# A change to a kernel

A Trainium2 kernel in Tile. Each change is traced through the code before it is run; then its result is given, and at the end why.

## The inputs

From the reference program:

~~~python
D_MODEL = 2048
BATCH = 1
SEQ = 128
DEPTH = 2
DEC_BATCH = 1
DEC_SEQ = 128
PAST_LEN = 128
GRID_W = 64
CHUNK = 128
QBLOCK = 128
A_WIDTH = 1024
A_GROUPS = 8
A_GDIM = A_WIDTH // A_GROUPS
NA_HEADS = 16
NA_HEAD_DIM = 64
NA_WIDTH = NA_HEADS * NA_HEAD_DIM
NA_KH_MAX = 8
NA_KW = 16
D_FF = 4 * D_MODEL
ROPE_THETA = 10000.0
EPS = 1e-6
N_MOD = 6
IN_COLS = 2 * A_WIDTH + 3 * NA_WIDTH + 2 * D_MODEL
SPLITS = [int(s) for s in np.cumsum([A_WIDTH, A_WIDTH, NA_WIDTH, NA_WIDTH, NA_WIDTH, D_MODEL])]
kernel_name = 'hybrid_gmlp_natten_prefix_diffusion_step'
_first_inputs = setup_inputs
_narrow_inputs = setup_inputs
~~~

The reference program's inputs, by name, type and shape:

~~~text
x_prompt: float32 [1, 128, 2048]
x_sample: float32 [1, 128, 2048]
cache_ctx_k: float32 [1, 2, 16, 128, 64]
cache_ctx_v: float32 [1, 2, 16, 128, 64]
c: float32 [1, 2048]
c_ctx: float32 [2048]
w_mod: float32 [2, 2048, 12288]
b_mod: float32 [2, 12288]
g_pre_mix: float32 [2, 2048]
g_post_mix: float32 [2, 2048]
g_pre_ffn: float32 [2, 2048]
g_post_ffn: float32 [2, 2048]
w_in: float32 [2, 2048, 9216]
sgu_ln_g: float32 [2, 1024]
sgu_ln_b: float32 [2, 1024]
sgu_w: float32 [2, 8, 128, 128]
sgu_b: float32 [2, 8, 128]
na_rpb: float32 [2, 16, 15, 31]
w_pa: float32 [2, 1024, 2048]
w_pb: float32 [2, 1024, 2048]
w_out: float32 [2, 2048, 2048]
w_ff1: float32 [2, 2048, 8192]
w_ff2: float32 [2, 8192, 2048]
~~~

## The kernel

This version passes the check below. Parts that the changes do not touch are left out, as marked.

~~~python
import numpy as np
import concourse.bass as bass
import concourse.tile as tile
from concourse import mybir
from concourse.masks import make_identity
F32 = mybir.dt.float32
BF16 = mybir.dt.bfloat16
F32R = mybir.dt.float32r
U8 = mybir.dt.uint8
AF = mybir.ActivationFunctionType
OP = mybir.AluOpType
AX = mybir.AxisListType
D = 2048
T = 256
DEPTH = 2
EPS = 1e-6
NEG = -3.0e38
RAW_BUFS = 6
MOD_BUFS = 4
SPLIT_BUFS = 4
U4_BUFS = 25
S2_BUFS = 5
LEAD = 7
START_MODS = [2, 2, 4, 4, 2, 2, 0]
MOD_QUADS = [(0, m, q) for q in range(4) for m in (1, 0)] + [
    (l, m, q) for l in range(DEPTH) for m in (1, 0, 2, 4, 3, 5) if l or m > 1 for q in range(4)]
BG_LIMIT = 5.0
MOD_LIMIT = 1.75
START_SPLIT = 3
ENDS = [20, 35, 44, 48]
PE_QUADS = set(range(16)) | {20, 21, 35, 36, 44, 45}
FIN_LAG = 6
MOD_AGE = 4
PACE = [0.75, 0.7, 0.85, 0.7]
S_WAIT = 24
S_STEP = 4
X_STEPS = [[(0, 4)], [(0, 4)], [(0, 4)], [(0, 2), (2, 4)]]
HOLD = 1
H_FIRST = 5
H_STEPS = [0, 0, 0, 0, 0, 0, 0, 0]
FILLS = [2, 2, 2, 2, 0, 0, 2, 2, 2]
MOD_ON_PE = [n in PE_QUADS for n in range(48)]
SWAP16 = [i ^ 16 for i in range(32)]
class Job:
    __slots__ = ("src", "raw", "group", "kh", "parts", "mod", "after")
    def __init__(self, src, group=None, kh=0, mod=None):
        self.src, self.group, self.kh, self.mod = src, group, kh, mod
        self.raw = self.parts = None
        self.after = 0
class Group:
    __slots__ = ("nk", "tok", "rhs", "post", "ps", "part", "acc")
    def __init__(self, nk, rhs, post, tok=False):
        self.nk, self.rhs, self.post, self.tok = nk, rhs, post, tok
        self.ps = self.acc = None
        self.part = False
def _metered(load, key, fn, fixed, per_k):
    def call(out, *a, **k):
        n = 1
        for d in out.shape[1:]:
            n *= d
        load[key] += fixed + per_k * n / 1000.0
        return fn(out, *a, **k)
    return call
class _Meter:
    def __init__(self, load, eng):
        self.load, self.eng = load, eng
    def __getattr__(self, name):
        fast = name in ("tensor_scalar", "tensor_copy")
        return _metered(self.load, "dve", getattr(self.eng, name), 0.08, 0.55 if fast else 1.05)
def body(tc, io):
    nc = tc.nc
    pools = [
        tc.tile_pool(name="const", bufs=1),
        tc.tile_pool(name="raw", bufs=RAW_BUFS),
        tc.tile_pool(name="mraw", bufs=MOD_BUFS),
        tc.tile_pool(name="spl", bufs=SPLIT_BUFS),
        tc.tile_pool(name="u4", bufs=U4_BUFS),
        tc.tile_pool(name="s2", bufs=S2_BUFS),
        tc.tile_pool(name="tiny", bufs=12),
        tc.tile_pool(name="psm", bufs=2, space=bass.MemoryType.PSUM),
        tc.tile_pool(name="psa", bufs=4, space=bass.MemoryType.PSUM),
        tc.tile_pool(name="psd", bufs=1, space=bass.MemoryType.DRAM),
    ]
    cst, rawp, mrawp, splp, u4p, s2p, tinyp, psm, psa, psd = [p.__enter__() for p in pools]
    ms = tc.manual_schedule()
    ms.__enter__()
    def u4(dt=F32):
        return u4p.tile([128, 1024], dt, tag="u4", name="u4")
    def s2(dt=F32):
        return s2p.tile([128, 512], dt, tag="s2", name="s2")
    def tiny(n):
        return tinyp.tile([128, 16], F32, tag="tiny", name="tiny")[:, :n]
    def aux():
        return psa.tile([128, 512], F32, tag="aux", name="aux")
    def v4(t, n=4):
        return t.rearrange("p (b t) -> p b t", b=n)
    def f(t):
        return t.bitcast(F32)
    load = dict(dve=0.0, act=0.0)
    act = _metered(load, "act", nc.scalar.activation, 0.2, 0.83)
    dve = _Meter(load, nc.vector)
    tt = dve.tensor_tensor
    X = {}
    def load_x(src):
        for c in range(4):
            X[c] = v4(u4())
            nc.sync.dma_start(X[c], src[:, 4 * c:4 * c + 4, :])
    cT = cst.tile([128, 16, 2], F32, name="cT")
    nc.sync.dma_start(cT, io["cT"])
    bmod = cst.tile([128, DEPTH, 6, 16], F32, name="bmod")
    nc.sync.dma_start(bmod, io["bmod"])
    gv = cst.tile([128, DEPTH, 4, 16], F32, name="gv")
    nc.sync.dma_start(gv, io["gv"])
    ropec = cst.tile([128, 2, 128], F32, name="ropec")
    nc.sync.dma_start(ropec, io["rope"])
    cmask = cst.tile([128, 128], U8, name="cmask")
    cmf = u4()[:, :128]
    nc.sync.dma_start(cmf, io["cmask"])
    nc.vector.tensor_copy(cmask, cmf)
    ident = cst.tile([128, 128], F32, name="ident")
    make_identity(nc, ident)
    ones = cst.tile([128, 128], F32, name="ones")
    dve.memset(ones, 1.0)
    epsb = cst.tile([128, 1], F32, name="epsb")
    dve.memset(epsb, EPS)
    neg = cst.tile([128, 1], F32, name="neg")
    dve.memset(neg, NEG)
    load_x(io["xT"])
    csw = cst.tile([128, 16, 32], F32, name="csw")
    dve.memset(csw, 0.0)
    act(csw[:, :, 0:2], cT, AF.Silu)
    c2 = u4()[:, :32]
    nc.sync.dma_start(c2, io["c2"].rearrange("g (p f) -> (g p) f", f=32))
    act(c2, c2, AF.Silu)
    sd = psd.tile([2, D], F32, name="sd")
    nc.sync.dma_start(sd.rearrange("g (p f) -> (g p) f", f=32), c2)
    mv = cst.tile([128, DEPTH, 6, 16, 2], F32, name="mv")
    sbc = cst.tile([128, 2, D], F32, name="sbc")
    junk = cst.tile([128, 1024], BF16, name="junk")
    def mat(l, m, kt, g):
        return mv[:, l, m, kt, g:g + 1]
    def derive(l, m, k0, nk):
        d = mv[:, l, m, k0:k0 + nk, :]
        if m in (1, 4):
            g = gv[:, l, 0 if m == 1 else 2, k0:k0 + nk]
            dve.scalar_tensor_tensor(d, d, 1.0, g[:, :, None].to_broadcast([128, nk, 2]), op0=OP.add, op1=OP.mult)
        elif m in (2, 5):
            g = gv[:, l, 1 if m == 2 else 3, k0:k0 + nk]
            tt(d, d, g[:, :, None].to_broadcast([128, nk, 2]), op=OP.mult)
    def mod_dot(job):
        l, m, q, k = job.mod
        if k == 0:
            modacc[l, m] = tiny(16).rearrange("p (k h g) -> p k h g", k=4, h=2)
        part = modacc[l, m]
# ... lines 155 to 164 left out
    bg, bgm = [], []
    def pump(queue):
        if queue:
            try:
                next(queue[0])
            except StopIteration:
                queue.pop(0)
    def drain(queue):
        while queue:
            pump(queue)
    def mod_fin(l, m, q, accs_ps):
        accs = s2()
        act(accs, accs_ps, AF.Copy)
        for _ in range(FIN_LAG):
            yield
        o = aux()
        for b in range(4):
            nc.tensor.transpose(o[:, b * 128:(b + 1) * 128], accs[:, b * 128:(b + 1) * 128], ident)
        yield
        d = mv[:, l, m, 4 * q:4 * q + 4, :]
        bm = bmod[:, l, m, 4 * q:4 * q + 4, None].to_broadcast([128, 4, 2])
        dve.tensor_reduce(d, o.rearrange("p (b i r) -> p b r i", b=4, i=4)[:, :, 0:2, :], axis=AX.X, op=OP.add)
        tt(d, d, bm, op=OP.add)
        derive(l, m, 4 * q, 4)
    def mod_mm(job):
        l, m, q, k = job.mod
        if k == 0:
            modacc[l, m] = aux()
        p = modacc[l, m]
        r = v4(job.raw, 2)
        for i in range(2):
            c = (2 * k + i) % 4
            nc.tensor.matmul(p[32 * c:32 * c + 32, :], csw[:, 2 * k + i, :], r[:, i, :],
                             start=k < 2, stop=k > 5, skip_group_check=True, tile_position=(0, 32 * c))
        if k == 7:
            bgm.append(mod_fin(l, m, q, p))
    def mod_jobs(n):
        l, m, q = MOD_QUADS[n]
        return [Job(io["wm"][8 * n + k], mod=(l, m, q, k)) for k in range(8)]
    def hi_lo(t, hi=None, lo=None):
        hi = u4(F32R) if hi is None else hi
        lo = u4(F32R) if lo is None else lo
        act(hi, t, AF.Copy)
        tt(lo, t, f(hi), op=OP.subtract)
        return hi, lo
    def ones_sum(o, t, first, last):
        n = t.shape[1]
        for b in range(n):
            nc.tensor.matmul(o[:, :T], ones, t[:, b, :], start=first and b == 0, stop=last and b == n - 1)
    def rms_cols(src):
        r = tiny(2)
        act(r, src, AF.Sqrt, bias=epsb, scale=1.0 / D)
        dve.reciprocal(r, r)
        return r
    def spread(r):
        o = aux()
        for g in range(2):
            nc.tensor.transpose(o[:, 128 * g:128 * g + 128], r[:, g:g + 1].to_broadcast([128, 128]), ident)
        return o
    def rms_diag(o):
        d = tiny(2)
        for g in range(2):
            dve.scalar_tensor_tensor(junk[:, :128], o[:, 128 * g:128 * g + 128], 1.0, ident, op0=OP.mult, op1=OP.mult,
                                     accum_out=d[:, g:g + 1])
        return rms_cols(d)
    def fold(acc, sq, first):
        s = v4(sq)
        tt(s[:, 0:2, :], s[:, 0:2, :], s[:, 2:4, :], op=OP.add)
        if first:
            tt(acc, s[:, 0, :], s[:, 1, :], op=OP.add)
        else:
            tt(s[:, 0, :], s[:, 0, :], s[:, 1, :], op=OP.add)
            tt(acc, acc, s[:, 0, :], op=OP.add)
    def make_h(hs, chunks, r2, l, ma, mb, steps):
        for _ in h_steps(hs, chunks, r2, l, ma, mb, steps):
            pass
    def h_steps(hs, chunks, r2, l, ma, mb, steps):
        todo = []
        def finish():
            t, hi, lo, s = todo.pop(0)
            tt(lo[:, s], t[:, s], f(hi[:, s]), op=OP.subtract)
        for c in chunks:
            t, hi, lo = u4(), u4(F32R), u4(F32R)
            tv = v4(t)
            b0 = 0
            for n in steps if c == 0 or len(chunks) == 1 else (4,):
                s = slice(b0 * T, (b0 + n) * T)
                tt(tv[:, b0:b0 + n, :], X[c][:, b0:b0 + n, :], r2[:, None, :T].to_broadcast([128, n, T]), op=OP.mult)
                for b in range(b0, b0 + n):
                    for g in range(2):
                        w = tv[:, b, 128 * g:128 * g + 128]
                        sc, sh = mat(l, ma, 4 * c + b, g), mat(l, mb, 4 * c + b, g)
                        if g == 0 or n == 1:
                            dve.tensor_scalar(w, w, sc, sh, op0=OP.mult, op1=OP.add)
                        else:
                            act(w, w, AF.Identity, scale=sc, bias=sh)
                act(hi[:, s], t[:, s], AF.Copy)
                todo.append((t, hi, lo, s))
                if len(todo) > 1:
                    finish()
                b0 += n
            hs.append((v4(hi), v4(lo)))
            yield
        finish()
        yield
    def split(job):
        wh = splp.tile([128, 2, 512], F32R, tag="wh", name="wh")
        wl = splp.tile([128, 2, 512], F32R, tag="wl", name="wl")
        r = v4(job.raw, 2)
        act(wh, r, AF.Copy)
        tt(wl, r, f(wh), op=OP.subtract)
        job.parts = (wh, wl)
    def mm_half(job):
        G = job.group
        if G.ps is None:
            G.ps = psm.tile([128, 1024], F32, tag="mm", name="mm")
        wh, wl = job.parts
        n = 4 if G.part else 4 * G.nk
        for j in range(2):
            kt = 2 * job.kh + j
            hh, hl = G.rhs[kt // 4]
            hh, hl = hh[:, kt % 4, :], hl[:, kt % 4, :]
            first, last = kt % n == 0, kt % n == n - 1
            if G.tok:
                for g in range(2):
                    o = G.ps[:, 512 * g:512 * g + 512]
                    s = slice(128 * g, 128 * g + 128)
                    nc.tensor.matmul(o, hh[:, s], wh[:, j, :], start=first, stop=False)
                    nc.tensor.matmul(o, hl[:, s], wh[:, j, :], start=False, stop=False)
                    nc.tensor.matmul(o, hh[:, s], wl[:, j, :], start=False, stop=last)
            else:
                for b in range(4):
# ... lines 297 to 301 left out
                    nc.tensor.matmul(o, wl[:, j, s], hh, start=False, stop=last, **kw)
    def gtiles(src, G):
        return [Job(src[k], G, k) for k in range(2 * G.nk)]
    def mixing(l, hs):
        S = {}
        st = S.setdefault
        pre, seq = [], []
        def open_layer():
            S["wsT"] = u4()
            nc.sync.dma_start(S["wsT"], io["wsT"][l])
            for n in ("lng", "lnb", "bs"):
                t = u4()
                nc.sync.dma_start(t, io[n][l:l + 1, :].to_broadcast([128, 1024]))
                S[n] = t
        def post_av(a):
            def post(ps):
                if a == 0:
                    S["av"] = [u4(), u4()]
                for g in range(2):
                    act(S["av"][g][:, 512 * a:512 * a + 512], ps[:, 512 * g:512 * g + 512], AF.Gelu_apprx_tanh)
            return post
        def post_au(a):
            def post(ps):
                t = u4()
                act(t, ps, AF.Gelu_apprx_tanh)
                st("u", []).append(t)
                if a == 0:
                    open_layer()
                else:
                    bg.append(sgu())
            return post
# ... lines 333 to 378 left out
        S["ybv"] = []
        def rope(ap):
            sh = v4(s2())
            dve.stream_shuffle(sh, ap, SWAP16)
            tt(ap, ap, ropec[:, 0:1, :].to_broadcast([128, 4, 128]), op=OP.mult)
            yield
            tt(sh, sh, ropec[:, 1:2, :].to_broadcast([128, 4, 128]), op=OP.mult)
            tt(ap, ap, sh, op=OP.add)
        def post_q(a):
            def post(ps):
                t = u4()
                act(t, ps, AF.Copy, scale=0.125)
                st("q", []).append(v4(t))
                bg.append(rope(v4(t)[:, :, 128:]))
            return post
        def post_k(a):
            def post(ps):
                p = v4(ps)
                if a == 0:
                    S["kp"] = u4()
                t = v4(u4())
                nc.sync.dma_start(t[:, :, 128:], io["ckT"][l][:, 4 * a:4 * a + 4, :])
                act(t[:, :, :128], p[:, :, 128:], AF.Copy)
                act(v4(S["kp"], 8)[:, 4 * a:4 * a + 4, :], p[:, :, :128], AF.Copy)
                st("kx", []).append(t)
                bg.append(rope(t[:, :, :128]))
                if a == 1:
                    nc.sync.dma_start(io["state_k"][l], S["kp"])
            return post
        def post_v(a):
            def post(ps):
                if a == 0:
                    S["v"] = [u4(), u4()]
                    load_bias(0)
                    S["cv"] = u4()
                    nc.sync.dma_start(S["cv"], io["cv"][l])
                for g in range(2):
                    act(S["v"][g][:, 512 * a:512 * a + 512], ps[:, 512 * g:512 * g + 512], AF.Copy)
                if a == 1:
                    nc.sync.dma_start(io["state_v"][l], S["v"][0])
                    bg.append(attention())
            return post
        def load_bias(t):
            b = s2()
            nc.sync.dma_start(b, io["bias"][l, t])
            S["bias", t] = b
        def attention():
            yb = [(u4(F32R), u4(F32R)) for _ in range(2)]
            for t in range(4):
# ... lines 428 to 439 left out
                P = u4()
# ... lines 441 to 481 left out
            for t in range(2):
# ... lines 483 to 490 left out
                P = u4()
# ... lines 492 to 530 left out
        def until(key):
            def go():
                while not S[key]:
                    pump(bg)
            return go
        def post_gate(key):
            def post(ps):
                t = u4()
                act(t, ps, AF.Tanh, scale=0.5)
                S[key] = t
            return post
        def post_pa(j):
            def post(ps):
                t = S.pop("sg")
                dve.scalar_tensor_tensor(t, t, 1.0, ps, op0=OP.add, op1=OP.mult)
                m[j] = t
            return post
        def post_pb(j):
            def post(ps):
                t = S.pop("sg")
                dve.scalar_tensor_tensor(t, t, 1.0, ps, op0=OP.add, op1=OP.mult)
                tt(t, t, m.pop(j), op=OP.add)
                hi, lo = u4(F32R), u4(F32R)
                act(hi, t, AF.Copy, scale=0.5)
                dve.scalar_tensor_tensor(lo, t, 0.5, f(hi), op0=OP.mult, op1=OP.subtract)
                mg.append((v4(hi), v4(lo)))
            return post
        Y = {"y": [], "acc": None}
        def post_out(o):
            def post(ps):
                if o == 0:
                    load_x(io["xT"] if l == 0 else xd)
                out_stats(Y, ps, o, l, 2)
            return post
# ... lines 565 to 576 left out
        for j in range(4):
            seq.append(gi(10 + j, post_gate("sg")))
            if j == 0:
                seq.append(until("yav"))
            seq.append(gtiles(io["pa"][l, j], Group(2, S["yav"], post_pa(j))))
        for j in range(4):
            seq.append(gi(14 + j, post_gate("sg")))
            if j == 0:
                seq.append(until("ybv"))
            seq.append(gtiles(io["pb"][l, j], Group(2, S["ybv"], post_pb(j))))
        for o in range(4):
            seq.append(gtiles(io["wo"][l, o], Group(4, mg, post_out(o))))
        return seq, Y
    def out_stats(Y, src, o, l, m):
        if o == 0:
            Y["acc"] = s2()[:, :T]
            act(tiny(1), epsb, AF.Sqrt)
        sq = u4()
        act(sq, src, AF.Square)
        fold(Y["acc"], sq, o == 0)
        if len(Y["y"]) <= o:
            Y["y"].append(u4())
        y = v4(Y["y"][o])
        s = v4(src)
        for b in range(4):
            for g in range(2):
                w = slice(128 * g, 128 * g + 128)
                act(y[:, b, w], s[:, b, w], AF.Copy, scale=mat(l, m, 4 * o + b, g))
    def ffn(l, hs):
        seq = []
        Y = {"y": [], "acc": None}
        def post_ff1(hid):
            def post(ps):
                t = u4()
                act(t, ps, AF.Relu)
                act(t, t, AF.Square)
                hi, lo = hi_lo(t)
                hid.append((v4(hi), v4(lo)))
            return post
        def post_ff2(c, o):
            def post(ps):
                if c == 0:
                    t = u4()
                    act(t, ps, AF.Copy)
                    Y["y"].append(t)
                else:
                    t = Y["y"][o]
                    tt(t, t, ps, op=OP.add)
                if c == 3:
                    out_stats(Y, t, o, l, 5)
            return post
        for c in range(4):
            hid = []
            for o in range(4):
                seq.append(gtiles(io["f1"][l, 4 * c + o], Group(4, hs, post_ff1(hid))))
            for o in range(4):
                seq.append(gtiles(io["f2"][l, o, 8 * c:8 * c + 8], Group(4, hid, post_ff2(c, o))))
        return seq, Y
    def boundary(Y, hs, nxt, spill=None):
        B = {}
        def fill(k):
            for _ in range(FILLS[k] if nxt else 0):
                advance()
                one_mod()
        def s1():
            fill(0)
            o = aux()
            for g in range(2):
                nc.tensor.matmul(o[:, 2 * g:2 * g + 2], Y["acc"][:, 128 * g:128 * g + 128], ones[:, 0:2],
                                 start=True, stop=True)
            fill(1)
            B["r"] = spread(rms_cols(o[:, 0:4:2]))
            fill(2)
        def s2_():
            o = B["r"]
            for c in range(4):
                y = v4(Y["y"][c])
                xc = X[c]
                sq = v4(u4()) if nxt else None
                for b0, b1 in X_STEPS[c]:
                    b = slice(b0, b1)
                    tt(y[:, b, :], y[:, b, :], o[:, None, :T].to_broadcast([128, b1 - b0, T]), op=OP.mult)
                    tt(xc[:, b, :], xc[:, b, :], y[:, b, :], op=OP.add)
                    if nxt is None:
                        nc.sync.dma_start(io["yT"][:, 4 * c + b0:4 * c + b1, :], xc[:, b, :])
                        continue
                    act(sq[:, b, :], xc[:, b, :], AF.Square)
                    if c == b0 == 0:
                        B["o"] = aux()
                    ones_sum(B["o"], sq[:, b, :], c == b0 == 0, c == 3 and b1 == 4)
                if spill is not None:
                    nc.sync.dma_start(spill[:, 4 * c:4 * c + 4, :], xc)
                if nxt is not None:
                    fill(3 + c)
        def s3():
            cols = rms_diag(B["o"])
            fill(7)
            r2 = spread(cols)
            fill(8)
            P["hold"] = False
            advance()
            B["h"] = h_steps(hs, range(4), r2, *nxt, (1, 1, 2))
            for _ in range(H_FIRST):
                next(B["h"])
        def step():
            next(B["h"])
        if nxt is None:
            return [s1, s2_]
        return [s1, s2_, s3], step
    modi = [0]
    items, loads, mloads, mods = [], [], [], []
    def take_quads(n):
        r = []
        for k in range(modi[0], modi[0] + n):
            r += [(j, MOD_ON_PE[k]) for j in mod_jobs(k)]
        modi[0] += n
        mods.extend(r)
        mloads.extend(j for j, _ in r)
        return r
    def lay(seq):
        for s in seq:
            if not isinstance(s, list):
                items.append(s)
                continue
            for j in s:
                items.append(j)
                loads.append(j)
    def to_end(n, halves, k):
        def go():
            P["end"] = 8 * n
            pace(halves, k)
        return go
    def pace(halves, k):
        P["t0"], P["m0"] = P["t"], P["md"]
        P["rate"] = (P["end"] - P["md"]) / (halves * k)
    def need(n):
        def go():
            while P["md"] < 8 * n:
                advance()
                one_mod()
            drain(bgm)
        return go
    def hold():
        P["hold"] = True
    hs = [[] for _ in range(2 * DEPTH)]
    start = {}
    def start_norm():
        acc = s2()[:, :T]
        for c in range(4):
            sq = u4()
            act(v4(sq), X[c], AF.Square)
            fold(acc, sq, c == 0)
        o = aux()
        for g in range(2):
            nc.tensor.matmul(o[:, 2 * g:2 * g + 2], acc[:, 128 * g:128 * g + 128], ones[:, 0:2], start=True, stop=True)
        act(acc, spread(rms_cols(o[:, 0:4:2]))[:, :T], AF.Copy)
        start["r2"] = acc
    def start_h(c):
        def go():
            drain(bgm)
            if c == 0:
                P["cap"] = 1
                advance()
            make_h(hs[0], [c], start["r2"], 0, 1, 0, (1, 1, 2))
            P["cap"] = SPLIT_BUFS if c == 3 else START_SPLIT
        return go
    def load_s():
        P["free"] = True
        P["s"] = [(g, slice(k, k + 1024)) for g in range(2) for k in (0, 1024)]
        P["s0"] = P["t"]
        pace(8 * (18 + 4 + 4 - LEAD), PACE[0])
    def spread_s(force=False):
        while P["s"] and (force or P["t"] >= P["s0"] + S_WAIT):
            g, k = P["s"].pop(0)
            nc.sync.dma_start(sbc[:, g, k], sd[g:g + 1, k].to_broadcast([128, 1024]))
            P["s0"] += S_STEP
    seqs = [mixing(0, hs[0]), ffn(0, hs[1]), mixing(1, hs[2]), ffn(1, hs[3])]
    lead = seqs[0][0][:LEAD]
    for gt in lead:
        gt[0].group.part = True
    take_quads(2)
    items += [8, start_norm, 8, start_h(0)]
    for q in range(4):
        for i, gt in enumerate(lead):
            if i == LEAD - 1 and q < 3:
                items.append(start_h(q + 1))
            for j in gt[2 * q:2 * q + 2]:
                j.after = len(mloads)
                items.append(j)
                loads.append(j)
            if q < 3:
                n = START_MODS[i]
                if i == 0:
                    nxt = take_quads(2)
                    del mloads[-16:]
                items.append(n)
                mloads += [j for j, _ in nxt[:n]]
                del nxt[:n]
    items.append(load_s)
    xd = psd.tile([128, 16, T], F32, name="xd")
    take_quads(len(MOD_QUADS) - 8)
    lay(seqs[0][0][LEAD:-4])
    items.append(need(12))
    lay(seqs[0][0][-4:])
    items.insert(len(items) - HOLD, hold)
    for i in range(1, 5):
        Y = seqs[i - 1][1]
        if i == 4:
            items += boundary(Y, None, None)
            break
        nxt = (i // 2, 1, 0) if i % 2 == 0 else (i // 2, 4, 3)
        items.append(need(ENDS[i - 1]))
        steps, step = boundary(Y, hs[i], nxt, xd if i == 2 else None)
        items += steps
        items.append(to_end(ENDS[i], 8 * (26 if i == 2 else 32), PACE[i]))
        first = seqs[i][0][0]
        for k in range(8):
            lay([first[k:k + 1]])
            items += [step] * H_STEPS[k]
        lay(seqs[i][0][1:-4])
        items.append(need((0, 24, 36, 48)[i]))
        lay(seqs[i][0][-4:])
        if i < 3:
            items.insert(len(items) - HOLD, hold)
    P = dict(nl=0, nm=0, ns=0, live=0, mlive=0, sp=0, cap=0, md=0, t=0, free=False, hold=False, t0=0, m0=0, rate=0.0, s=[], s0=0, end=8 * ENDS[0])
    def fetch(j, pool, tag):
        j.raw = pool.tile([128, 1024], F32, tag=tag, name=tag)
        j.after = P["t"]
        nc.sync.dma_start(j.raw, j.src)
    def advance():
        while True:
            moved = False
            if P["nm"] < len(mloads) and P["mlive"] < MOD_BUFS:
                fetch(mloads[P["nm"]], mrawp, "mraw")
                P["nm"] += 1
                P["mlive"] += 1
                moved = True
            if P["hold"]:
                if moved:
                    continue
                return
            if P["nl"] < len(loads) and P["live"] < RAW_BUFS and loads[P["nl"]].after <= P["nm"]:
                fetch(loads[P["nl"]], rawp, "raw")
                P["nl"] += 1
                P["live"] += 1
                moved = True
            if P["ns"] < P["nl"] and P["sp"] < P["cap"]:
                split(loads[P["ns"]])
                P["ns"] += 1
                P["sp"] += 1
                P["live"] -= 1
                moved = True
            if not moved:
                return
    def one_mod():
        j, on_pe = mods[P["md"]]
        if not on_pe:
            spread_s(True)
        (mod_mm if on_pe else mod_dot)(j)
        P["md"] += 1
        P["mlive"] -= 1
    def quota():
        return P["m0"] + P["rate"] * (P["t"] - P["t0"])
    def ease():
        for k in load:
            load[k] = max(0.0, load[k] - 2.62)
    for it in items:
        advance()
        if callable(it):
            it()
        elif isinstance(it, int):
# ... lines 848 to 850 left out
        else:
            pump(bgm)
            if max(load.values()) < BG_LIMIT:
                pump(bg)
            mm_half(it)
            P["sp"] -= 1
            P["t"] += 1
            spread_s()
            if P["free"] and P["md"] < min(P["nm"], P["end"], quota()) and P["t"] - mods[P["md"]][0].after >= MOD_AGE:
                if not mods[P["md"]][1]:
                    if load["dve"] < MOD_LIMIT:
                        one_mod()
                elif P["md"] + 1 < P["nm"] and P["t"] - mods[P["md"] + 1][0].after >= MOD_AGE:
                    one_mod()
                    one_mod()
            ease()
            G = it.group
            if G.part and it.kh % 2:
                if it.kh == 1:
                    G.acc = u4()
                    act(G.acc, G.ps, AF.Copy)
                else:
                    tt(G.acc, G.acc, G.ps, op=OP.add)
                G.ps = None
                if it.kh == 7:
                    G.post(G.acc)
                    G.acc = None
            elif it.kh == 2 * G.nk - 1:
                G.post(G.ps)
# ... lines 880 to 883 left out
def _tiles(w):
    n, g = w.shape[-2] // 256, w.shape[-1] // 512
    w = w.reshape(w.shape[:-2] + (n, 2, 128, g, 512))
    w = np.moveaxis(w, -2, -5)
    w = np.swapaxes(w, -3, -2)
    return np.ascontiguousarray(w).reshape(w.shape[:-2] + (1024,))
def _layout(I):
    f32 = np.float32
    L = DEPTH
    A = {}
# ... lines 894 to 904 left out
    A["f1"] = _tiles(I["w_ff1"])
    A["f2"] = _tiles(I["w_ff2"])
    pe = _tiles(I["w_mod"]).reshape(L, 6, 4, 8, 128, 1024)
    wm = np.empty((len(MOD_QUADS), 8, 128, 1024), f32)
    for n, (l, m, q) in enumerate(MOD_QUADS):
        c0 = m * D + q * 512
        wm[n] = pe[l, m, q] if MOD_ON_PE[n] else np.moveaxis(
            I["w_mod"][l][:, c0:c0 + 512].T.reshape(4, 128, 2, 1024), 2, 1).reshape(8, 128, 1024)
    A["wm"] = wm.reshape(-1, 128, 1024)
    A["c2"] = np.stack([I["c_ctx"], I["c"][0]])
    A["wsT"] = I["sgu_w"].transpose(0, 3, 1, 2).reshape(L, 128, 1024)
    A["bs"] = I["sgu_b"].reshape(L, 1024)
    A["lng"] = I["sgu_ln_g"]
    A["lnb"] = I["sgu_ln_b"]
    A["ckT"] = I["cache_ctx_k"][0].transpose(0, 1, 3, 2).reshape(L, 8, 128, 128).transpose(0, 2, 1, 3)
    A["cv"] = I["cache_ctx_v"][0].transpose(0, 2, 1, 3).reshape(L, 128, 1024)
    cols = np.arange(64)
# ... lines 922 to 924 left out
    bias = I["na_rpb"][:, :, ridx[:, None, :, None], cidx[None, :, None, :]]
    bias = bias.reshape(L, 4, 2, 2, 128, 128).transpose(0, 1, 4, 3, 2, 5)
# ... lines 927 to 929 left out
    A["cmask"] = np.tile(~ok, (2, 2)).astype(f32)
# ... lines 931 to 933 left out
    rope = np.zeros((128, 2, 128), f32)
# ... lines 935 to 938 left out
        rope[p, 0] = np.cos(ang.astype(np.float64))
        rope[p, 1] = np.sin(ang.astype(np.float64)) * (-1.0 if d % 32 < 16 else 1.0)
    A["rope"] = rope
    return {k: np.ascontiguousarray(v) for k, v in A.items()}
def kernel(**inputs):
# ... lines 944 to 947 left out
    io = {}
    for n, a in arrays.items():
        io[n] = nc.dram_tensor(n, a.shape, mybir.dt.from_np(a.dtype), kind="ExternalInput").ap()
    for n, s in (("yT", (128, 16, T)), ("state_k", (DEPTH, 128, 1024)), ("state_v", (DEPTH, 128, 1024))):
        io[n] = nc.dram_tensor(n, s, F32, kind="ExternalOutput").ap()
# ... lines 953 to 961 left out
~~~

## The check

Each version is built for the chip and then run in the instruction-level simulator with its race detector on. The run must end, and the outputs must be finite and agree with the reference within bounds. A version can fail by a data race, a semaphore race, a deadlock, NaN or inf, wrong values, a read of memory that it has not written, or a refusal by the build. The simulator fills memory that was never written with NaN and refuses most reads of bytes that still belong to an earlier tile. Tile gives a tile its slot at its first write; tiles of one tag take their slots in the order in which the code first writes them, while other ready work may be reordered; a deadlock over slots is found when the kernel is built. The race detector takes semaphore waits and drains, with what follows from them, as order. Queue order serves between TensorE's matmuls and transposes, except in the row-tile case below; on another engine it does not order a compute instruction's write after an earlier compute instruction's read, whatever the distance. It also counts as data races, when nothing orders them, two engines on one PSUM bank and 32-partition quadrant, reads included; two matmuls from different row tiles of one tiling mode into one bank and quadrant; and two Pool instructions in which different Q7 cores both read or both write the same 16 partitions, the cores being counted from each operand's start partition. A wait on an engine's compute instruction covers its earlier compute instructions. Most reads of SBUF or PSUM bytes last written under another tensor's name are refused, padding included.

## Change 1, to the kernel above

~~~diff
--- before.py
+++ after.py
@@ -21,30 +21,37 @@
 U4_BUFS = 25
 S2_BUFS = 5
 LEAD = 7
-START_MODS = [2, 2, 4, 4, 2, 2, 0]
-MOD_QUADS = [(0, m, q) for q in range(4) for m in (1, 0)] + [
-    (l, m, q) for l in range(DEPTH) for m in (1, 0, 2, 4, 3, 5) if l or m > 1 for q in range(4)]
+START_MODS = [2, 2, 2, 2, 4, 4, 0]
+MOD_QUADS = []
+for _l in range(DEPTH):
+    for _ms in ((1, 0), (2,), (4, 3), (5,)):
+        MOD_QUADS += [(_l, _m, _q) for _q in range(4) for _m in _ms]
 BG_LIMIT = 5.0
-MOD_LIMIT = 1.75
+MOD_LIMIT = [2.0, 2.0, 2.0, 2.0]
 START_SPLIT = 3
-ENDS = [20, 35, 44, 48]
-PE_QUADS = set(range(16)) | {20, 21, 35, 36, 44, 45}
-FIN_LAG = 6
+FINE_MODS = [0, 4, 4, 0, 0, 0, 0]
+ENDS = [18, 33, 42, 48]
+PE_QUADS = set(range(11)) | {18, 19, 33, 34, 42, 43}
+FIN_LAG = 4
 MOD_AGE = 4
-PACE = [0.75, 0.7, 0.85, 0.7]
-S_WAIT = 24
+START_BUFS = 6
+PACE = [0.6, 0.6, 0.85, 0.7]
+S_START = 60
 S_STEP = 4
 X_STEPS = [[(0, 4)], [(0, 4)], [(0, 4)], [(0, 2), (2, 4)]]
 HOLD = 1
-H_FIRST = 5
-H_STEPS = [0, 0, 0, 0, 0, 0, 0, 0]
+H_STEPS = [3, 0, 0, 1]
+H_FLUSH = (2, 3)
+H_DRAIN = (2, 3)
+X_BUFS = 6
+X_LEAD = 16
 FILLS = [2, 2, 2, 2, 0, 0, 2, 2, 2]
 MOD_ON_PE = [n in PE_QUADS for n in range(48)]
 SWAP16 = [i ^ 16 for i in range(32)]
 class Job:
-    __slots__ = ("src", "raw", "group", "kh", "parts", "mod", "after")
-    def __init__(self, src, group=None, kh=0, mod=None):
-        self.src, self.group, self.kh, self.mod = src, group, kh, mod
+    __slots__ = ("src", "raw", "group", "kh", "parts", "mod", "fine", "after", "extra")
+    def __init__(self, src, group=None, kh=0, mod=None, fine=False):
+        self.src, self.group, self.kh, self.mod, self.fine = src, group, kh, mod, fine
         self.raw = self.parts = None
         self.after = 0
 class Group:
@@ -108,15 +115,16 @@
     cT = cst.tile([128, 16, 2], F32, name="cT")
     nc.sync.dma_start(cT, io["cT"])
     bmod = cst.tile([128, DEPTH, 6, 16], F32, name="bmod")
-    nc.sync.dma_start(bmod, io["bmod"])
     gv = cst.tile([128, DEPTH, 4, 16], F32, name="gv")
-    nc.sync.dma_start(gv, io["gv"])
     ropec = cst.tile([128, 2, 128], F32, name="ropec")
-    nc.sync.dma_start(ropec, io["rope"])
     cmask = cst.tile([128, 128], U8, name="cmask")
-    cmf = u4()[:, :128]
-    nc.sync.dma_start(cmf, io["cmask"])
-    nc.vector.tensor_copy(cmask, cmf)
+    csw = cst.tile([128, 16, 32], F32, name="csw")
+    dve.memset(csw, 0.0)
+    act(csw[:, :, 0:2], cT, AF.Silu)
+    sbc = cst.tile([128, 2, D], F32, name="sbc")
+    c2 = sbc[:, 0, :32]
+    nc.sync.dma_start(c2, io["c2"].rearrange("g (p f) -> (g p) f", f=32))
+    act(c2, c2, AF.Silu)
     ident = cst.tile([128, 128], F32, name="ident")
     make_identity(nc, ident)
     ones = cst.tile([128, 128], F32, name="ones")
@@ -125,17 +133,8 @@
     dve.memset(epsb, EPS)
     neg = cst.tile([128, 1], F32, name="neg")
     dve.memset(neg, NEG)
-    load_x(io["xT"])
-    csw = cst.tile([128, 16, 32], F32, name="csw")
-    dve.memset(csw, 0.0)
-    act(csw[:, :, 0:2], cT, AF.Silu)
-    c2 = u4()[:, :32]
-    nc.sync.dma_start(c2, io["c2"].rearrange("g (p f) -> (g p) f", f=32))
-    act(c2, c2, AF.Silu)
     sd = psd.tile([2, D], F32, name="sd")
-    nc.sync.dma_start(sd.rearrange("g (p f) -> (g p) f", f=32), c2)
     mv = cst.tile([128, DEPTH, 6, 16, 2], F32, name="mv")
-    sbc = cst.tile([128, 2, D], F32, name="sbc")
     junk = cst.tile([128, 1024], BF16, name="junk")
     def mat(l, m, kt, g):
         return mv[:, l, m, kt, g:g + 1]
@@ -172,35 +171,37 @@
     def drain(queue):
         while queue:
             pump(queue)
-    def mod_fin(l, m, q, accs_ps):
-        accs = s2()
-        act(accs, accs_ps, AF.Copy)
+    def mod_fin(l, m, k0, nb, accs_ps):
+        accs = s2()[:, :128 * nb]
+        act(accs, accs_ps[:, :128 * nb], AF.Copy)
         for _ in range(FIN_LAG):
             yield
         o = aux()
-        for b in range(4):
+        for b in range(nb):
             nc.tensor.transpose(o[:, b * 128:(b + 1) * 128], accs[:, b * 128:(b + 1) * 128], ident)
         yield
-        d = mv[:, l, m, 4 * q:4 * q + 4, :]
-        bm = bmod[:, l, m, 4 * q:4 * q + 4, None].to_broadcast([128, 4, 2])
-        dve.tensor_reduce(d, o.rearrange("p (b i r) -> p b r i", b=4, i=4)[:, :, 0:2, :], axis=AX.X, op=OP.add)
+        d = mv[:, l, m, k0:k0 + nb, :]
+        bm = bmod[:, l, m, k0:k0 + nb, None].to_broadcast([128, nb, 2])
+        ot = o[:, :128 * nb].rearrange("p (b i r) -> p b r i", b=nb, i=4)
+        dve.tensor_reduce(d, ot[:, :, 0:2, :], axis=AX.X, op=OP.add)
         tt(d, d, bm, op=OP.add)
-        derive(l, m, 4 * q, 4)
+        derive(l, m, k0, nb)
     def mod_mm(job):
         l, m, q, k = job.mod
-        if k == 0:
+        nk, k0, nb = (4, 4 * (k % 4), 2) if job.fine else (2, 2 * k, 4)
+        if k0 == 0:
             modacc[l, m] = aux()
         p = modacc[l, m]
-        r = v4(job.raw, 2)
-        for i in range(2):
-            c = (2 * k + i) % 4
-            nc.tensor.matmul(p[32 * c:32 * c + 32, :], csw[:, 2 * k + i, :], r[:, i, :],
-                             start=k < 2, stop=k > 5, skip_group_check=True, tile_position=(0, 32 * c))
-        if k == 7:
-            bgm.append(mod_fin(l, m, q, p))
+        r = v4(job.raw, nk)
+        for kt in range(k0, k0 + nk):
+            c = kt % 4
+            nc.tensor.matmul(p[32 * c:32 * c + 32, :128 * nb], csw[:, kt, :], r[:, kt - k0, :],
+                             start=kt < 4, stop=kt > 11, skip_group_check=True, tile_position=(0, 32 * c))
+        if k0 + nk == 16:
+            bgm.append(mod_fin(l, m, 4 * q + (2 * (k // 4) if job.fine else 0), nb, p))
     def mod_jobs(n):
         l, m, q = MOD_QUADS[n]
-        return [Job(io["wm"][8 * n + k], mod=(l, m, q, k)) for k in range(8)]
+        return [Job(io["wm"][8 * n + k], mod=(l, m, q, k), fine=n < 2) for k in range(8)]
     def hi_lo(t, hi=None, lo=None):
         hi = u4(F32R) if hi is None else hi
         lo = u4(F32R) if lo is None else lo
@@ -235,38 +236,36 @@
         else:
             tt(s[:, 0, :], s[:, 0, :], s[:, 1, :], op=OP.add)
             tt(acc, acc, s[:, 0, :], op=OP.add)
-    def make_h(hs, chunks, r2, l, ma, mb, steps):
-        for _ in h_steps(hs, chunks, r2, l, ma, mb, steps):
-            pass
-    def h_steps(hs, chunks, r2, l, ma, mb, steps):
-        todo = []
+    def h_part(todo, tiles, r2, l, ma, mb, c, steps, flush):
         def finish():
             t, hi, lo, s = todo.pop(0)
-            tt(lo[:, s], t[:, s], f(hi[:, s]), op=OP.subtract)
-        for c in chunks:
-            t, hi, lo = u4(), u4(F32R), u4(F32R)
-            tv = v4(t)
-            b0 = 0
-            for n in steps if c == 0 or len(chunks) == 1 else (4,):
-                s = slice(b0 * T, (b0 + n) * T)
-                tt(tv[:, b0:b0 + n, :], X[c][:, b0:b0 + n, :], r2[:, None, :T].to_broadcast([128, n, T]), op=OP.mult)
-                for b in range(b0, b0 + n):
-                    for g in range(2):
-                        w = tv[:, b, 128 * g:128 * g + 128]
-                        sc, sh = mat(l, ma, 4 * c + b, g), mat(l, mb, 4 * c + b, g)
-                        if g == 0 or n == 1:
-                            dve.tensor_scalar(w, w, sc, sh, op0=OP.mult, op1=OP.add)
-                        else:
-                            act(w, w, AF.Identity, scale=sc, bias=sh)
-                act(hi[:, s], t[:, s], AF.Copy)
-                todo.append((t, hi, lo, s))
-                if len(todo) > 1:
-                    finish()
-                b0 += n
-            hs.append((v4(hi), v4(lo)))
+            tt(lo[:, s, :], t[:, s, :], f(hi[:, s, :]), op=OP.subtract)
+        t, hi, lo = tiles
+        for b0, n in steps:
+            s = slice(b0, b0 + n)
+            if r2 is not None:
+                tt(t[:, s, :], X[c][:, s, :], r2[:, None, :T].to_broadcast([128, n, T]), op=OP.mult)
+            for b in range(b0, b0 + n):
+                for g in range(2):
+                    w = t[:, b, 128 * g:128 * g + 128]
+                    sc, sh = mat(l, ma, 4 * c + b, g), mat(l, mb, 4 * c + b, g)
+                    if g == 0 or n == 1:
+                        dve.tensor_scalar(w, w, sc, sh, op0=OP.mult, op1=OP.add)
+                    else:
+                        act(w, w, AF.Identity, scale=sc, bias=sh)
+            act(hi[:, s, :], t[:, s, :], AF.Copy)
+            todo.append((t, hi, lo, s))
+            if len(todo) > 1:
+                finish()
+        while flush and todo:
+            finish()
+    def h_steps(hs, r2, l, ma, mb):
+        todo = []
+        for c in range(4):
+            t, hi, lo = v4(u4()), v4(u4(F32R)), v4(u4(F32R))
+            hs.append((hi, lo))
+            h_part(todo, (t, hi, lo), r2, l, ma, mb, c, ((0, 1), (1, 1), (2, 2)) if c == 0 else ((0, 4),), c in H_FLUSH)
             yield
-        finish()
-        yield
     def split(job):
         wh = splp.tile([128, 2, 512], F32R, tag="wh", name="wh")
         wl = splp.tile([128, 2, 512], F32R, tag="wl", name="wl")
@@ -279,7 +278,7 @@
         if G.ps is None:
             G.ps = psm.tile([128, 1024], F32, tag="mm", name="mm")
         wh, wl = job.parts
-        n = 4 if G.part else 4 * G.nk
+        n = (2 if job.kh < 2 else 4) if G.part else 4 * G.nk
         for j in range(2):
             kt = 2 * job.kh + j
             hh, hl = G.rhs[kt // 4]
@@ -587,13 +586,27 @@
         for o in range(4):
             seq.append(gtiles(io["wo"][l, o], Group(4, mg, post_out(o))))
         return seq, Y
-    def out_stats(Y, src, o, l, m):
+    def out_stats(Y, src, o, l, m, plus=None):
         if o == 0:
             Y["acc"] = s2()[:, :T]
             act(tiny(1), epsb, AF.Sqrt)
         sq = u4()
-        act(sq, src, AF.Square)
-        fold(Y["acc"], sq, o == 0)
+        if o < 3:
+            if plus is not None:
+                tt(src, src, plus, op=OP.add)
+            act(sq, src, AF.Square)
+            fold(Y["acc"], sq, o == 0)
+        else:
+            ends = [slice(0, 512), slice(512, 1024)]
+            if plus is not None:
+                for e in ends:
+                    tt(src[:, e], src[:, e], plus[:, e], op=OP.add)
+            for e in ends:
+                act(sq[:, e], src[:, e], AF.Square)
+            for e in range(2):
+                s = v4(sq)[:, 2 * e:2 * e + 2, :]
+                tt(s[:, 0, :], s[:, 0, :], s[:, 1, :], op=OP.add)
+                tt(Y["acc"], Y["acc"], s[:, 0, :], op=OP.add)
         if len(Y["y"]) <= o:
             Y["y"].append(u4())
         y = v4(Y["y"][o])
@@ -619,11 +632,11 @@
                     t = u4()
                     act(t, ps, AF.Copy)
                     Y["y"].append(t)
-                else:
+                elif c < 3:
                     t = Y["y"][o]
                     tt(t, t, ps, op=OP.add)
-                if c == 3:
-                    out_stats(Y, t, o, l, 5)
+                else:
+                    out_stats(Y, Y["y"][o], o, l, 5, ps)
             return post
         for c in range(4):
             hid = []
@@ -635,9 +648,11 @@
     def boundary(Y, hs, nxt, spill=None):
         B = {}
         def fill(k):
-            for _ in range(FILLS[k] if nxt else 0):
+            for _ in range(FILLS[k] if nxt and k < len(FILLS) else 0):
                 advance()
                 one_mod()
+                if P["md"] % 8 == 0:
+                    next(bgm[-1], None)
         def s1():
             fill(0)
             o = aux()
@@ -673,16 +688,21 @@
             fill(7)
             r2 = spread(cols)
             fill(8)
+            B["h"] = h_steps(hs, r2, *nxt)
+            steps(H_STEPS[0])()
             P["hold"] = False
-            advance()
-            B["h"] = h_steps(hs, range(4), r2, *nxt, (1, 1, 2))
-            for _ in range(H_FIRST):
-                next(B["h"])
-        def step():
-            next(B["h"])
+        def steps(n):
+            def go():
+                for _ in range(n):
+                    if B.setdefault("n", 0) in H_DRAIN:
+                        drain(bgm)
+                    B["n"] += 1
+                    next(B["h"])
+                fill(8 + B["n"])
+            return go
         if nxt is None:
             return [s1, s2_]
-        return [s1, s2_, s3], step
+        return [s1, s2_, s3], steps
     modi = [0]
     items, loads, mloads, mods = [], [], [], []
     def take_quads(n):
@@ -708,7 +728,8 @@
         return go
     def pace(halves, k):
         P["t0"], P["m0"] = P["t"], P["md"]
-        P["rate"] = (P["end"] - P["md"]) / (halves * k)
+        P["ml"] = MOD_LIMIT[k]
+        P["rate"] = (P["end"] - P["md"]) / (halves * PACE[k])
     def need(n):
         def go():
             while P["md"] < 8 * n:
@@ -718,7 +739,21 @@
         return go
     def hold():
         P["hold"] = True
+    def extra(n):
+        def go():
+            P["xb"] = n
+        return go
     hs = [[] for _ in range(2 * DEPTH)]
+    def start_v():
+        nc.sync.dma_start(bmod, io["bmod"])
+        nc.sync.dma_start(gv, io["gv"])
+    def start_rest():
+        nc.sync.dma_start(ropec, io["rope"])
+        start["m"] = u4()[:, :128]
+        nc.sync.dma_start(start["m"], io["cmask"])
+        nc.sync.dma_start(sd.rearrange("g (p f) -> (g p) f", f=32), c2)
+    def start_mask():
+        dve.tensor_copy(cmask, start["m"])
     start = {}
     def start_norm():
         acc = s2()[:, :T]
@@ -731,22 +766,27 @@
             nc.tensor.matmul(o[:, 2 * g:2 * g + 2], acc[:, 128 * g:128 * g + 128], ones[:, 0:2], start=True, stop=True)
         act(acc, spread(rms_cols(o[:, 0:4:2]))[:, :T], AF.Copy)
         start["r2"] = acc
-    def start_h(c):
+        scale_x(0)
+    def scale_x(*cs):
+        for c in cs:
+            tt(X[c], X[c], start["r2"][:, None, :].to_broadcast([128, 4, T]), op=OP.mult)
+    def start_h(c, steps=((0, 1), (1, 1), (2, 2))):
         def go():
             drain(bgm)
-            if c == 0:
+            if steps[0][0] == 0:
+                start["t"] = X[c], v4(u4(F32R)), v4(u4(F32R))
+                hs[0].append(start["t"][1:])
+            if P["cap"] == 0:
                 P["cap"] = 1
                 advance()
-            make_h(hs[0], [c], start["r2"], 0, 1, 0, (1, 1, 2))
+            h_part([], start["t"], None, 0, 1, 0, c, steps, True)
             P["cap"] = SPLIT_BUFS if c == 3 else START_SPLIT
         return go
     def load_s():
         P["free"] = True
-        P["s"] = [(g, slice(k, k + 1024)) for g in range(2) for k in (0, 1024)]
-        P["s0"] = P["t"]
-        pace(8 * (18 + 4 + 4 - LEAD), PACE[0])
+        pace(8 * (18 + 4 + 4 - LEAD), 0)
     def spread_s(force=False):
-        while P["s"] and (force or P["t"] >= P["s0"] + S_WAIT):
+        while P["s"] and (force or P["t"] >= P["s0"]):
             g, k = P["s"].pop(0)
             nc.sync.dma_start(sbc[:, g, k], sd[g:g + 1, k].to_broadcast([128, 1024]))
             P["s0"] += S_STEP
@@ -754,24 +794,38 @@
     lead = seqs[0][0][:LEAD]
     for gt in lead:
         gt[0].group.part = True
-    take_quads(2)
-    items += [8, start_norm, 8, start_h(0)]
+    def more(i, n, nxt):
+        items.append(n)
+        mloads.extend(j for j, _ in nxt[:n])
+        del nxt[:n]
+    def lead_job(j):
+        j.after = len(mloads)
+        items.append(j)
+        loads.append(j)
+    first = take_quads(2)
+    mods[:] = nxt = [first[8 * m + 4 * c + k] for c in range(2) for m in range(2) for k in range(4)]
+    mloads[:] = [j for j, _ in nxt[:8]]
+    nxt = nxt[8:]
+    load_x(io["xT"])
+    items += [start_v, 4, start_norm, lambda: drain(bgm), 4, start_h(0, ((0, 1), (1, 1))), lambda: scale_x(1, 2, 3)]
+    for i, gt in enumerate(lead):
+        if i == LEAD - 1:
+            items.append(start_h(0, ((2, 2),)))
+        lead_job(gt[0])
+        more(i, FINE_MODS[i], nxt)
     for q in range(4):
         for i, gt in enumerate(lead):
             if i == LEAD - 1 and q < 3:
                 items.append(start_h(q + 1))
-            for j in gt[2 * q:2 * q + 2]:
-                j.after = len(mloads)
-                items.append(j)
-                loads.append(j)
+            for j in gt[2 * q:2 * q + 2] if q else gt[1:2]:
+                lead_job(j)
+            if i == 4 and q < 2:
+                items.append(start_mask if q else start_rest)
             if q < 3:
-                n = START_MODS[i]
                 if i == 0:
                     nxt = take_quads(2)
                     del mloads[-16:]
-                items.append(n)
-                mloads += [j for j, _ in nxt[:n]]
-                del nxt[:n]
+                more(i, START_MODS[i], nxt)
     items.append(load_s)
     xd = psd.tile([128, 16, T], F32, name="xd")
     take_quads(len(MOD_QUADS) - 8)
@@ -779,6 +833,7 @@
     items.append(need(12))
     lay(seqs[0][0][-4:])
     items.insert(len(items) - HOLD, hold)
+    items.insert(len(items) - X_LEAD, extra(X_BUFS))
     for i in range(1, 5):
         Y = seqs[i - 1][1]
         if i == 4:
@@ -786,19 +841,23 @@
             break
         nxt = (i // 2, 1, 0) if i % 2 == 0 else (i // 2, 4, 3)
         items.append(need(ENDS[i - 1]))
-        steps, step = boundary(Y, hs[i], nxt, xd if i == 2 else None)
-        items += steps
-        items.append(to_end(ENDS[i], 8 * (26 if i == 2 else 32), PACE[i]))
+        chain, steps = boundary(Y, hs[i], nxt, xd if i == 2 else None)
+        items += chain
+        items.append(extra(0))
+        items.append(to_end(ENDS[i], 8 * (26 if i == 2 else 32), i))
         first = seqs[i][0][0]
-        for k in range(8):
-            lay([first[k:k + 1]])
-            items += [step] * H_STEPS[k]
+        for j, n in zip(first, H_STEPS[1:]):
+            lay([[j]])
+            items.append(steps(n))
+        lay([first[len(H_STEPS) - 1:]])
         lay(seqs[i][0][1:-4])
         items.append(need((0, 24, 36, 48)[i]))
         lay(seqs[i][0][-4:])
         if i < 3:
             items.insert(len(items) - HOLD, hold)
-    P = dict(nl=0, nm=0, ns=0, live=0, mlive=0, sp=0, cap=0, md=0, t=0, free=False, hold=False, t0=0, m0=0, rate=0.0, s=[], s0=0, end=8 * ENDS[0])
+            items.insert(len(items) - X_LEAD, extra(X_BUFS))
+    P = dict(nl=0, nm=0, ns=0, live=0, mlive=0, xlive=0, sp=0, cap=0, md=0, t=0, free=False, hold=False, xb=0, ml=0.0, t0=0, m0=0, rate=0.0, s0=S_START,
+             s=[(g, slice(k, k + 1024)) for g in range(2) for k in (0, 1024)], end=8 * ENDS[0])
     def fetch(j, pool, tag):
         j.raw = pool.tile([128, 1024], F32, tag=tag, name=tag)
         j.after = P["t"]
@@ -806,10 +865,16 @@
     def advance():
         while True:
             moved = False
-            if P["nm"] < len(mloads) and P["mlive"] < MOD_BUFS:
-                fetch(mloads[P["nm"]], mrawp, "mraw")
+            if P["nm"] < len(mloads) and (P["mlive"] < MOD_BUFS or P["xlive"] < (START_BUFS if P["nm"] < 64 else P["xb"])):
+                j = mloads[P["nm"]]
+                j.extra = P["mlive"] >= MOD_BUFS
+                if j.extra:
+                    fetch(j, u4p, "u4")
+                    P["xlive"] += 1
+                else:
+                    fetch(j, mrawp, "mraw")
+                    P["mlive"] += 1
                 P["nm"] += 1
-                P["mlive"] += 1
                 moved = True
             if P["hold"]:
                 if moved:
@@ -834,7 +899,7 @@
             spread_s(True)
         (mod_mm if on_pe else mod_dot)(j)
         P["md"] += 1
-        P["mlive"] -= 1
+        P["xlive" if j.extra else "mlive"] -= 1
     def quota():
         return P["m0"] + P["rate"] * (P["t"] - P["t0"])
     def ease():
@@ -858,15 +923,15 @@
             spread_s()
             if P["free"] and P["md"] < min(P["nm"], P["end"], quota()) and P["t"] - mods[P["md"]][0].after >= MOD_AGE:
                 if not mods[P["md"]][1]:
-                    if load["dve"] < MOD_LIMIT:
+                    if load["dve"] < P["ml"]:
                         one_mod()
                 elif P["md"] + 1 < P["nm"] and P["t"] - mods[P["md"] + 1][0].after >= MOD_AGE:
                     one_mod()
                     one_mod()
             ease()
             G = it.group
-            if G.part and it.kh % 2:
-                if it.kh == 1:
+            if G.part and it.kh in (0, 1, 3, 5, 7):
+                if it.kh == 0:
                     G.acc = u4()
                     act(G.acc, G.ps, AF.Copy)
                 else:
@@ -905,10 +970,12 @@
     A["f1"] = _tiles(I["w_ff1"])
     A["f2"] = _tiles(I["w_ff2"])
     pe = _tiles(I["w_mod"]).reshape(L, 6, 4, 8, 128, 1024)
+    fine = I["w_mod"][0][:, :2 * D].reshape(4, 4, 128, 2, 8, 256)[:, :, :, :, :2]
+    fine = fine.transpose(3, 4, 0, 2, 1, 5).reshape(2, 8, 128, 1024)
     wm = np.empty((len(MOD_QUADS), 8, 128, 1024), f32)
     for n, (l, m, q) in enumerate(MOD_QUADS):
         c0 = m * D + q * 512
-        wm[n] = pe[l, m, q] if MOD_ON_PE[n] else np.moveaxis(
+        wm[n] = fine[m] if n < 2 else pe[l, m, q] if MOD_ON_PE[n] else np.moveaxis(
             I["w_mod"][l][:, c0:c0 + 512].T.reshape(4, 128, 2, 1024), 2, 1).reshape(8, 128, 1024)
     A["wm"] = wm.reshape(-1, 128, 1024)
     A["c2"] = np.stack([I["c_ctx"], I["c"][0]])
~~~

### Trace

1. The diff, hunk by hunk.
 - Constants: `MOD_QUADS` is reordered, `ENDS` becomes `[18, 33, 42, 48]`, `PE_QUADS` shrinks, `H_STEPS` becomes `[3, 0, 0, 1]`, and `H_DRAIN`, `X_BUFS`, `START_BUFS` and `FINE_MODS` arrive. `FILLS` stays.
 - Prologue: several DMAs move into `start_v` and `start_rest`; `c2` becomes `sbc[:, 0, :32]`.
 - `mod_fin`/`mod_mm`: a fine form for quads 0 and 1, with 256 columns in `aux`.
 - `h_part`/`h_steps`: one generator step per chunk; the start works in place on X.
 - `mm_half` and the acc line: lead groups evacuate after kh 0, 1, 3, 5, 7.
 - `out_stats`: halves for o = 3, and a `plus` operand.
 - `boundary`: `fill` bounded by `len(FILLS)`, `steps(n)` spread among the first jobs.
 - `advance`: up to six extra mod tiles in tag `u4`.
 - `_layout`: a `fine` weight array.

2. Fine layout. Columns `[:2*D]` reshape to (2, 8, 256), the first two 256-blocks are kept, and the transpose gives (m, half, k-group, 128, 4, 256). `fine[m]` job k is then half k//4, k-group k%4. `mod_mm` has `nk, k0, nb = 4, 4*(k%4), 2`, views raw as [128,4,256] and finishes blocks `2*(k//4)` onward. Index and data agree.

3. Fine PSUM. kt 0..3 open columns of quadrants c = 0..3 with `start=kt < 4`, kt 12..15 close them. Each half takes a fresh `aux()` at k0 == 0. All have row position 0, so only column tiles differ; the Trainium skill's TensorE and PSUM pages treat different quadrants of a bank as independent. Closed.

4. Do `mods` and `mloads` keep one order? `mods[:]` is half 0 of both quads, then half 1. `mloads` gets the first 8, then 4 + 4 from `FINE_MODS`; each later q adds 2+2+2+2+4+4 = 16. The orders match; the ints total 4+4+8+48 = 64 jobs, eight quads.

5. Start of h. Blocks 0 and 1 need half 0 of both m: eight mods, then `drain(bgm)` in `start_h`. Blocks 2 and 3 wait for `start_h(0, ((2, 2),))` at i = 6, after the eight fine mods. Lead kh 0 uses kt 0 and 1 only, with n = 2; kh 1 uses kt 2 and 3. `X[0]` is scaled in `start_norm`, the others by `scale_x(1, 2, 3)`, each before its use. Closed.

6. `c2` in `sbc`: who overwrites it? `spread_s` from t = 60, or forced by the first non-PE quad, 11. `start_rest` stores it at q = 0, i = 4, near t = 12. Tile tracks the later sbc write against that read, and the sd read after its write. Closed by `P["t"] >= P["s0"]` with `S_START = 60`.

7. Tag `u4` at the end of mixing: mg 8, X 4, extras 6, Y up to 4, one sq: 23 of 25. At the end of ffn: hid 8, X 4, y 4, extras 6, sq 1: again 23. No cycle is shown by these counts.

8. `out_stats` with `plus`: SBUF `src` and one PSUM `plus`; the Trainium skill's PSUM page permits one PSUM tensor input on VectorE. For o = 3, sq is squared in two halves before folding into an acc already written at o = 0. Closed.

9. Which quads does boundary i = 1 need? `nxt = (0, 4, 3)`. The new order gives l = 0: quads 0-7 for (1,0), 8-11 for m = 2, 12-19 for (4,3). Quad 18 is (0,4,3) and quad 19 is (0,3,3), that is, blocks kt 12..15 of m = 4 and m = 3. Chunk 3 reads `mat(l, ma, 4 * c + b, g)` and `mat(l, mb, 4 * c + b, g)` with 4c+b = 12..15, so it needs both.

10. How many mods are done on entry? `need(ENDS[0])` stops at 8·18 = 144, and the main loop is capped by `P["end"]` = 144. Quad 17 is not in `PE_QUADS`, so the double `one_mod` cannot overshoot. Entry is md = 144; quads 18 and 19 are jobs 144..159, sixteen jobs.

11. How many do the fills run? `FILLS = [2, 2, 2, 2, 0, 0, 2, 2, 2]`: seven twos, 14 jobs. `s1` runs indices 0-2, `s2_` 3-6, `s3` 7 and 8. Afterwards md = 158: quad 18 is complete, quad 19 lacks k = 6 and 7. `steps` calls `fill(8 + B["n"])`; with n = 3 this is `fill(11)`, and `k < len(FILLS)` is false, so zero jobs.

12. Do the two remaining jobs run before chunk 3? `steps(3)` in `s3` makes chunks 0, 1 and 2. Then `zip(first, H_STEPS[1:])` lays job 0, steps(0), job 1, steps(0), job 2, steps(1). Only the main loop's pacing can issue them in between. `to_end` sets rate (264-158)/(256·0.6) = 0.69, so quota after job 0 is 158.69 and that test passes.

13. The remaining test is `P["t"] - mods[P["md"]][0].after >= MOD_AGE`, MOD_AGE = 4, with `j.after = P["t"]` set in `fetch`. At most 4 + 6 = 10 mods are in flight, so with md = 144 at most jobs 144..153 are fetched before the boundary. Jobs 158 and 159 are fetched inside the fills, at T0, since t moves only at an `mm_half` item. After jobs 0, 1, 2 the age is 1, 2, 3. The test is false each time.

14. Can `drain(bgm)` at n = 3 supply it? `bgm` gets quad 19's `mod_fin` only when `k0 + nk == 16`, which is job 159, not yet issued. The drain finishes quad 18 only. So `next(B["h"])` emits chunk 3 with `sh = mat(0, 3, 12..15, g)` before any write to `mv[:, 0, 3, 12:16, :]`.

15. What do those bytes hold? `mv` is a `cst` tile with no memset printed; its only printed writers are in `mod_fin` and `derive`. mod_dot is partly left out, but it handles off-PE quads, and quad 19 is in `PE_QUADS`. The pool has one buffer per name, so no earlier tile is seen there. Tile orders accesses in written order, so the late write comes after this read and cannot feed it. The simulator's fill, NaN, enters as `sh` in `tensor_scalar` and as bias in `act`.

16. Other boundaries: i = 2 needs quads 24-31, all below 33, so it is sound. i = 3 starts at 42·8 = 336 with quads 42 and 43 = (1,4,3) and (1,3,3), and meets the same shortfall: 14 fills and ages up to 3.

17. Weighing: the start phase and slot counts close. The shortfall of two mods before chunk 3 is fixed by issue counts and met on every schedule. NaN goes through hi/lo into the ffn matmuls and on to `yT`. The forecast is NaN; naming it a never-written read is the nearest alternative.

Verdict before the run: it produces NaN or inf (chance of passing: 5 in 100).

### Result

The version read memory that it had not written, or went out of bounds.

~~~text
RuntimeError: Attempt to read data for sbuf tensor mv_110 (id: 17) accessed memory that's uninitialized
~~~

## Trying a fix

Steps 9 to 14 found this: `mv_110` is the `mv` tile, and chunk 3 reads its m = 3 blocks 12 to 15 with jobs 158 and 159 unissued. Boundary i = 3 lacks jobs 350 and 351 likewise. `FILLS` must supply sixteen jobs, not fourteen.

~~~diff
--- before.py
+++ after.py
@@ -46,5 +46,5 @@
 X_BUFS = 6
 X_LEAD = 16
-FILLS = [2, 2, 2, 2, 0, 0, 2, 2, 2]
+FILLS = [2, 2, 2, 2, 2, 0, 2, 2, 2]
 MOD_ON_PE = [n in PE_QUADS for n in range(48)]
 SWAP16 = [i ^ 16 for i in range(32)]
~~~

Sixteen fills bring `md` to 160, 280 and 352, so the second quad's `mod_fin` is queued by `fill(8)`, and `drain(bgm)` at n = 2 writes its blocks before chunk 3. The quad's `aux` tile now opens beside `B["r"]` and `B["o"]`: three of four slots. Extras in `u4` stay at most six. The main risk is a later fault that the stopped run hid, or a slot shift from the changed pacing. Chance of passing: 83 in 100.

The patched version passed the check.

The run confirms that sixteen fill jobs satisfy the check, though the patched version was not run on a chip. "`FILLS` must supply sixteen jobs" is too strong: a `need` call before chunk 3 could issue the last two. The patch cures the fault and keeps the change's parts. `fill(11)` still adds nothing, so a smaller sum of `FILLS`, or a smaller `ENDS[0]` or `ENDS[2]`, would bring a shortfall back.

## Why change 1 failed

The deciding rule is Tile's: it keeps the written order of a read and a write of the same bytes, so a write written later cannot feed the read. Before the change, `need(20)` and `need(44)` finished and drained the scale and shift quads before those boundaries. A chip would take whatever bytes lie there as the shift, so the numbers would be unreliable (not run).

The trace in hindsight. The cause was reached; the end named for it was not. Steps 11 to 13 decided it, with step 14's point that quad 19's `mod_fin` was not queued.

Step 14, "The drain finishes quad 18 only", is false at n = 3: the drain at n = 2 had already finished that quad. Step 15, "The simulator's fill, NaN, enters as `sh`", is false: the message shows the read refused as uninitialized. Step 17, "The forecast is NaN", missed likewise; the never-written read it called "the nearest alternative" is what was reported.

The shortfall step 16 names for i = 3 is real, and the patched version does not have it. The passing run settles the doubts on fine layout and slots in the simulator. Step 15 notes that `mod_dot` is partly left out.

To carry over. When a change reorders a producer list, or lets a consumer phase start before all its producers are issued, count the producer jobs issued before each consumer read, index guards and age tests included, against the jobs that read needs.
